# Rescheduling of the Hyena spectrum products, their sums, the inverse transforms and the gating within the projection slots of each layer

A Trainium2 kernel in raw Bass, reviewed for correctness before it was run.

## The reference

~~~python
import math
import jax
import jax.numpy as jnp
from jax import lax
import numpy as np
D_MODEL = 1024
BATCH = 1
SEQ = 256
DEPTH = 2
DEC_BATCH = 1
DEC_SEQ = 256
PAST_LEN = 128
GLA_HEADS = 4
GLA_DK = 64
GLA_DV = 128
GLA_KW = GLA_HEADS * GLA_DK
GLA_WIDTH = GLA_HEADS * GLA_DV
GLA_GATE_RANK = 16
GLA_GATE_TEMP = 16.0
GLA_CHUNK = 64
HY_WIDTH = D_MODEL - GLA_WIDTH
HY_ORDER = 2
HY_DIRS = 2
HY_SHORT = 3
HY_BANDS = 8
HY_EMB = 1 + 2 * HY_BANDS
HY_FFN = 64
HY_N_FILT = HY_ORDER * HY_DIRS * HY_WIDTH
HY_FAST_DECAY = 0.3
HY_SLOW_DECAY = 1.5
HY_DECAY_TARGET = 1e-2
D_FF = -(-8 * D_MODEL // (3 * 256)) * 256
NORM_EPS = 1e-6
IN_SIZES = (GLA_KW, GLA_KW, GLA_WIDTH, GLA_WIDTH, 2 * GLA_GATE_RANK, (HY_ORDER + 1) * HY_WIDTH)
IN_WIDTH = sum(IN_SIZES)
kernel_name = "hybrid_gla_hyena_encoder"
def rmsnorm(x, w):
    xf = x.astype(jnp.float32)
    y = xf * lax.rsqrt(jnp.mean(xf * xf, axis=-1, keepdims=True) + NORM_EPS)
    return (y * w.astype(jnp.float32)).astype(x.dtype)
def gla_chunk_scan(q, k, v, g):
    B, H, T, DK = q.shape
    DV = v.shape[-1]
    C = GLA_CHUNK
    NC = T // C
    def chunks(a):
        return jnp.moveaxis(a.reshape(B, H, NC, C, a.shape[-1]), 2, 0)
    qc, kc, vc, gc = chunks(q), chunks(k), chunks(v), chunks(g)
    bc = jnp.cumsum(gc, axis=-2)
    lower = jnp.tril(jnp.ones((C, C), dtype=bool))[:, :, None]
    def step(S, inp):
        qi, ki, vi, bi = inp
        o_inter = jnp.einsum('bhik,bhkv->bhiv', qi * jnp.exp(bi), S)
        diff = jnp.where(lower, bi[:, :, :, None, :] - bi[:, :, None, :, :], -jnp.inf)
        A = jnp.einsum('bhik,bhjk,bhijk->bhij', qi, ki, jnp.exp(diff))
        o = o_inter + jnp.einsum('bhij,bhjv->bhiv', A, vi)
        b_last = bi[:, :, -1:, :]
        S = jnp.exp(b_last[:, :, 0, :, None]) * S + jnp.einsum(
            'bhjk,bhjv->bhkv', ki * jnp.exp(b_last - bi), vi)
        return S, o
    S0 = jnp.zeros((B, H, DK, DV), jnp.float32)
    _, o = lax.scan(step, S0, (qc, kc, vc, bc))
    return jnp.moveaxis(o, 0, 2).reshape(B, H, T, DV)
def gla_group(q, k, v, r, g_lr, wg_f, bg_f, wg_b, bg_b, norm_w):
    B, T, _ = q.shape
    def heads(a, d):
        return a.reshape(B, T, GLA_HEADS, d).transpose(0, 2, 1, 3).astype(jnp.float32)
    qh = heads(q, GLA_DK) * (GLA_DK ** -0.5)
    kh = heads(k, GLA_DK)
    vh = heads(v, GLA_DV)
    lr_f, lr_b = jnp.split(g_lr, 2, axis=-1)
    def log_gate(z, w, b):
        return jax.nn.log_sigmoid(heads(z @ w + b, GLA_DK)) / GLA_GATE_TEMP
    g_f = log_gate(lr_f, wg_f, bg_f)
    g_b = log_gate(lr_b, wg_b, bg_b)
    rev = lambda a: jnp.flip(a, axis=2)
    o = gla_chunk_scan(qh, kh, vh, g_f) + rev(gla_chunk_scan(rev(qh), rev(kh), rev(vh), rev(g_b)))
    o = rmsnorm(o.transpose(0, 2, 1, 3), norm_w)
    return o.reshape(B, T, GLA_WIDTH).astype(r.dtype) * jax.nn.silu(r)
def short_conv_centred(u, w, b):
    T = u.shape[1]
    up = jnp.pad(u, ((0, 0), (1, 1), (0, 0)))
    return up[:, :T] * w[0] + up[:, 1:T + 1] * w[1] + up[:, 2:] * w[2] + b
def hyena_filters(L, w1, b1, freq1, w2, b2, freq2, w3):
    t = jnp.linspace(0.0, 1.0, L, dtype=jnp.float32)[:, None]
    pos_w = (2.0 * math.pi / L) * jnp.arange(L, dtype=jnp.float32)[:, None]
    bands = jnp.linspace(1e-4, HY_BANDS - 1.0, HY_BANDS, dtype=jnp.float32)
    feats = jnp.concatenate([t, jnp.cos(bands * pos_w), -jnp.sin(bands * pos_w)], axis=-1)
    feats = feats.astype(w1.dtype)
    hid = jnp.sin(freq1 * (feats @ w1 + b1))
    hid = jnp.sin(freq2 * (hid @ w2 + b2))
    filt = (hid @ w3).astype(jnp.float32).reshape(L, HY_ORDER, HY_DIRS, HY_WIDTH)
    max_decay = math.log(HY_DECAY_TARGET) / HY_FAST_DECAY
    min_decay = math.log(HY_DECAY_TARGET) / HY_SLOW_DECAY
    deltas = jnp.abs(jnp.linspace(min_decay, max_decay, HY_WIDTH, dtype=jnp.float32))
    filt = filt * jnp.exp(-t * deltas)[:, None, None, :]
    fwd, bwd = filt[:, :, 0], filt[:, :, 1]
    kern = jnp.concatenate([fwd, jnp.zeros_like(fwd[:1]), jnp.flip(bwd[1:], axis=0)], axis=0)
    return jnp.fft.rfft(kern, axis=0)
def fft_long_conv(u, k_freq, d):
    L = u.shape[1]
    uf = u.astype(jnp.float32)
    y = jnp.fft.irfft(jnp.fft.rfft(uf, n=2 * L, axis=1) * k_freq, n=2 * L, axis=1)[:, :L]
    return (y + uf * d.astype(jnp.float32)).astype(u.dtype)
def hyena_group(u, conv_w, conv_b, w1, b1, freq1, w2, b2, freq2, w3, skip, norm_w):
    u = short_conv_centred(u, conv_w, conv_b)
    v, x1, x2 = jnp.split(u, HY_ORDER + 1, axis=-1)
    k_freq = hyena_filters(u.shape[1], w1, b1, freq1, w2, b2, freq2, w3)
    z = x1 * fft_long_conv(v, k_freq[:, 0], skip[0])
    z = x2 * fft_long_conv(z, k_freq[:, 1], skip[1])
    return rmsnorm(z, norm_w)
def encoder_layer(x, norm_mix, w_in, gla_wg_f, gla_bg_f, gla_wg_b, gla_bg_b, gla_norm,
                  hy_conv_w, hy_conv_b, hy_w1, hy_b1, hy_freq1, hy_w2, hy_b2, hy_freq2, hy_w3,
                  hy_skip, hy_norm, w_out, norm_ffn, w_gate, w_up, w_down):
    h = rmsnorm(x, norm_mix)
    proj = jnp.einsum('btd,de->bte', h, w_in)
    q, k, v, r, g_lr, hy_in = jnp.split(proj, np.cumsum(IN_SIZES)[:-1].tolist(), axis=-1)
    o_gla = gla_group(q, k, v, r, g_lr, gla_wg_f, gla_bg_f, gla_wg_b, gla_bg_b, gla_norm)
    o_hy = hyena_group(hy_in, hy_conv_w, hy_conv_b, hy_w1, hy_b1, hy_freq1, hy_w2, hy_b2,
                       hy_freq2, hy_w3, hy_skip, hy_norm)
    x = x + jnp.einsum('bte,ed->btd', jnp.concatenate([o_gla, o_hy], axis=-1), w_out)
    h = rmsnorm(x, norm_ffn)
    ff = jax.nn.silu(h @ w_gate) * (h @ w_up)
    return x + ff @ w_down
def encoder_trunk(x, weights, norm_final):
    for layer in range(DEPTH):
        x = encoder_layer(x, *[w[layer] for w in weights])
    return rmsnorm(x, norm_final)
def setup_inputs(seed: int = 0) -> dict:
    key = jax.random.key(seed)
    keys = jax.random.split(key, 26)
    def nrm(i, shape, scale):
        return scale * jax.random.normal(keys[i], shape, jnp.float32)
    L = DEPTH
    return {
        'x_prompt': nrm(0, (BATCH, SEQ, D_MODEL), 1.0),
        'x_sample': nrm(1, (DEC_BATCH, DEC_SEQ, D_MODEL), 1.0),
        'norm_mix': 1.0 + nrm(2, (L, D_MODEL), 0.02),
        'w_in': nrm(3, (L, D_MODEL, IN_WIDTH), D_MODEL ** -0.5),
        'gla_wg_f': nrm(4, (L, GLA_GATE_RANK, GLA_KW), GLA_GATE_RANK ** -0.5),
        'gla_bg_f': nrm(5, (L, GLA_KW), 0.1),
        'gla_wg_b': nrm(6, (L, GLA_GATE_RANK, GLA_KW), GLA_GATE_RANK ** -0.5),
        'gla_bg_b': nrm(7, (L, GLA_KW), 0.1),
        'gla_norm': 1.0 + nrm(8, (L, GLA_DV), 0.02),
        'hy_conv_w': nrm(9, (L, HY_SHORT, (HY_ORDER + 1) * HY_WIDTH), 0.5),
        'hy_conv_b': nrm(10, (L, (HY_ORDER + 1) * HY_WIDTH), 0.02),
        'hy_w1': nrm(11, (L, HY_EMB, HY_FFN), HY_EMB ** -0.5),
        'hy_b1': nrm(12, (L, HY_FFN), 0.1),
        'hy_freq1': 1.0 + nrm(13, (L, HY_FFN), 0.02),
        'hy_w2': nrm(14, (L, HY_FFN, HY_FFN), HY_FFN ** -0.5),
        'hy_b2': nrm(15, (L, HY_FFN), 0.1),
        'hy_freq2': 1.0 + nrm(16, (L, HY_FFN), 0.02),
        'hy_w3': nrm(17, (L, HY_FFN, HY_N_FILT), 0.01),
        'hy_skip': nrm(18, (L, HY_ORDER, HY_WIDTH), 0.1),
        'hy_norm': 1.0 + nrm(19, (L, HY_WIDTH), 0.02),
        'w_out': nrm(20, (L, D_MODEL, D_MODEL), D_MODEL ** -0.5),
        'norm_ffn': 1.0 + nrm(21, (L, D_MODEL), 0.02),
        'w_gate': nrm(22, (L, D_MODEL, D_FF), D_MODEL ** -0.5),
        'w_up': nrm(23, (L, D_MODEL, D_FF), D_MODEL ** -0.5),
        'w_down': nrm(24, (L, D_FF, D_MODEL), D_FF ** -0.5),
        'norm_final': 1.0 + nrm(25, (D_MODEL,), 0.02),
    }
def reference(x_prompt, x_sample, norm_mix, w_in, gla_wg_f, gla_bg_f, gla_wg_b, gla_bg_b,
              gla_norm, hy_conv_w, hy_conv_b, hy_w1, hy_b1, hy_freq1, hy_w2, hy_b2, hy_freq2,
              hy_w3, hy_skip, hy_norm, w_out, norm_ffn, w_gate, w_up, w_down, norm_final):
    weights = (norm_mix, w_in, gla_wg_f, gla_bg_f, gla_wg_b, gla_bg_b, gla_norm,
               hy_conv_w, hy_conv_b, hy_w1, hy_b1, hy_freq1, hy_w2, hy_b2, hy_freq2, hy_w3,
               hy_skip, hy_norm, w_out, norm_ffn, w_gate, w_up, w_down)
    y_prompt = encoder_trunk(x_prompt, weights, norm_final)
    y_sample = encoder_trunk(x_sample, weights, norm_final)
    return (y_prompt, y_sample)
_drawn_inputs = setup_inputs
def setup_inputs(seed=0):
    import zlib
    import numpy as np
    out = dict(_drawn_inputs(seed))
    spreads = {}
    factors = {'gla_bg_f': 3.488,
     'gla_bg_b': 3.5,
     'gla_norm': 5.228,
     'hy_freq1': 3.156,
     'hy_freq2': 2.682,
     'hy_norm': 2.991,
     'norm_ffn': 2.913,
     'norm_final': 2.812}
    for name, (base, spread) in spreads.items():
        noise = np.random.default_rng([zlib.crc32(name.encode()), seed]).standard_normal(out[name].shape)
        drawn = base * np.exp(spread * noise) if base else spread * noise
        out[name] = jnp.asarray(drawn.astype(out[name].dtype))
    for name, factor in factors.items():
        out[name] = (out[name] * factor).astype(out[name].dtype)
    return out
~~~

## The kernel before

This version passed the check below.

Parts that the change does not touch are left out, as marked.

~~~python
import math
from contextlib import ExitStack
import numpy as np
import concourse.bass as bass
from concourse import mybir
F32 = mybir.dt.float32
F32R = mybir.dt.float32r
U8 = mybir.dt.uint8
ALU = mybir.AluOpType
ACT = mybir.ActivationFunctionType
P = 128
D_MODEL, SEQ, NSEQ, DEPTH = 1024, 256, 2, 2
TOK = SEQ * NSEQ
HEADS, DK, DV, RANK, TEMP = 4, 64, 128, 16, 16.0
HY, ORDERS = 512, 2
EMB, FFN_HY = 17, 64
D_FF = 2816
EPS = 1e-6
KT = D_MODEL // P
FT = D_FF // P
CT = HY // P
TT = TOK // P
HALF = D_MODEL // 2
U_GLR = 0
U_OUT = 25
U_FFN = U_OUT + KT
U_DOWN = U_FFN + 2 * FT
UNITS = U_DOWN + FT
RING, RAW = 3, 2
KINDS = (("glr", 0), ("q", 0), ("q", 1), ("k", 0), ("k", 1), ("v", 0), ("hv", 0), ("hv", 1), ("hv", 2), ("hv", 3),
         ("v", 1), ("x1", 0), ("x1", 1), ("x1", 2), ("x1", 3), ("v", 2), ("v", 3),
         ("x2", 0), ("x2", 1), ("x2", 2), ("x2", 3), ("r", 0), ("r", 1), ("r", 2), ("r", 3))
BRANCH = {"hv": 0, "x1": CT, "x2": 2 * CT}
EVACS = [sum(k in ("v", "r") for k, _ in KINDS[:t + 1]) for t in range(U_OUT)]
CONVS = [sum(k in BRANCH for k, _ in KINDS[:t + 1]) for t in range(U_OUT)]
GROUP = 3
OUT_BANKS = ((2, 3), (4, 5), (0, 1), (6, 7))
DOWN_BANKS = ((6, 7), (0, 1), (2, 3), (4, 5))
START_BANKS = ((0, 1), (2, 3), (6, 7), (4, 5))
FREE_BANKS = (0, 1, 6, 7)
LEVELS = (128, 64, 32, 16, 8, 4, 2, 1)
MASKED = (16, 8, 4, 2, 1)
BLOCK = 64
NEAR = 2 * MASKED[0]
STEPS = ((0,), (1, 2), (3, 4, 5), (6, 7))
STEP_OF = (0, 1, 1, 2, 2, 2, 3, 3)
PUTS = (0, 0, 0, 6)
FACT = 6
LA, FB = 2, 4
V_AT = {(7, 0): 0, (11, 1): 1, (16, 0): 2, (17, 0): 3}
T_AT = {(10, 0): 0, (12, 0): 1, (16, 1): 2, (19, 1): 3}
D_AT = {(10, 1): 0, (11, 0): 1, (15, 0): 2, (15, 1): 3, (18, 1): 4, (19, 0): 5, (21, 0): 6, (21, 1): 7}
B_AT = {(13, 0): 0, (14, 1): 1, (17, 1): 2, (18, 0): 3, (20, 0): 4, (20, 1): 5, (22, 1): 6, (23, 0): 7}
W3_AT = {(5, 0): (0, 0), (5, 1): (0, 1), (7, 1): (1, 0), (8, 0): (1, 1)}
S_AT = ({(6, 0): (0, 2), (6, 1): (2, 4), (8, 1): (4, 6), (9, 0): (6, 8)},
        {(0, 1): (0, 2), (1, 1): (2, 4), (2, 1): (4, 6), (3, 1): (6, 8)})
C_CW = 0
C_CB = C_CW + 3 * 12
C_GN = C_CB + 12
C_BG = C_GN + 1
C_HN = C_BG + HEADS
C_B1 = C_HN + CT
C_F1 = C_B1 + 1
C_B2 = C_F1 + 1
C_F2 = C_B2 + 1
C_Z = C_F2 + 1
C_MISC = C_Z + HEADS * P
C_W1 = C_MISC
C_W2 = C_W1 + FFN_HY
C_W3 = C_MISC + ORDERS * HY
N_PAR = C_W3 + ORDERS * HY
SKIP_ROW = 64
K_ID = 0
K_FEAT = K_ID + P + P // 2
K_DFT = K_FEAT + SEQ
K_INV = K_DFT + 4 * 2 * P
K_WIN = K_INV + 4 * P
N_CST = K_WIN + 2 * HY
COMPS = 4
F_NET1, F_NET2, F_W3A, F_W3B = 5, 8, 11, 14
def aside(g):
    n = g % UNITS
    if n in (U_FFN, U_FFN + 1):
        return n - U_FFN
    return n if n < 2 and g >= UNITS else None
RINGED = [g for g in range(DEPTH * UNITS) if aside(g) is None]
PLACE = {g: i for i, g in enumerate(RINGED)}
class Signal:
    def __init__(self, sem, per_layer):
        self.sem, self.per_layer = sem, per_layer
    def at(self, L, n):
        return L * self.per_layer + n
class Steps:
    def __init__(self, sem):
        self.sem, self.n = sem, 0
    def next(self):
        self.n += 1
        return self.n
def build(nc, x_d, units_d, par_d, cst_d, mask_d, gain_d, y_d):
    with ExitStack() as ctx:
        base = (nc.sbuf_base + 63) // 64 * 64
        place = [base]
        def sb(name, cols, dt=F32, at=None):
            size = cols * (1 if dt == U8 else 4)
            off = at
            if at is None:
                off = place[0]
                place[0] += (size + 31) // 32 * 32
            return nc.alloc_sbuf_tensor_at(name, [P, cols], dt, offset=off)
        def sem(name):
            return ctx.enter_context(nc.semaphore(name))
        x = sb("x", TT * D_MODEL)[:, :].rearrange("p (t d) -> p t d", t=TT)
        h_hi = sb("h_hi", KT * TOK, F32R)[:, :].rearrange("p (k t) -> p k t", k=KT)
        h_lo = sb("h_lo", KT * TOK, F32R)[:, :].rearrange("p (k t) -> p k t", k=KT)
        w_raw = sb("w_raw", RAW * 1024)[:, :].rearrange("p (r c) -> p r c", r=RAW)
        w_hi = sb("w_hi", RING * 1024, F32R)[:, :].rearrange("p (r c) -> p r c", r=RING)
        w_lo = sb("w_lo", RING * 1024, F32R)[:, :].rearrange("p (r c) -> p r c", r=RING)
# ... lines 118 to 126 left out
        ones = sb("ones", P)
        oss = sb("oss", HEADS * TT)
        u_tok = sb("u_tok", 2 * HY, at=xs_at)[:, :].rearrange("p (t c) -> p t c", t=2)
        prod = sb("prod", 2 * HY, at=xs_at + 8 * HY)[:, :].rearrange("p (r c) -> p r c", r=2)
# ... lines 131 to 152 left out
        spec_at = place[0]
        spec = sb("spec", COMPS * HY)[:, :].rearrange("p (f c) -> p f c", f=COMPS)
        assert place[0] <= nc.sbuf_usable_end, (place[0], nc.sbuf_usable_end)
        hid_hi = sb("hid_hi", FT * TOK, F32R, at=mix)[:, :].rearrange("p (f t) -> p f t", f=FT)
        hid_lo = sb("hid_lo", FT * TOK, F32R, at=mix + 4 * FT * TOK)[:, :].rearrange("p (f t) -> p f t", f=FT)
        net_at = u_at + 8 * 4 * TOK
        assert mix + 8 * FT * TOK <= net_at
        ab = [t.rearrange("p (t k) c -> p t k c", t=2) for t in (spec, u[:, 8:12])]
        arg = sb("arg", SEQ, at=net_at)
        turn = sb("turn", SEQ, at=net_at + 4 * SEQ)
# ... lines 163 to 182 left out
        inv = cst[:, K_INV:K_WIN].rearrange("p (f t) -> p f t", f=4)
        even_odd = ((prod[:, 0], prod[:, 1]), (spec[:, 0], spec[:, 1]))
        win = cst[:, K_WIN:N_CST].rearrange("p (t c) -> p t c", t=2)
        ps = ctx.enter_context(nc.psum_tensor("ps", [P, 8, TOK], F32))
# ... lines 187 to 218 left out
        o_ms = Signal(sem("s_o_ms"), 1)
        o_rms = Signal(sem("s_o_rms"), 1)
        o_inv = Signal(sem("s_o_inv"), 1)
        osc = Signal(sem("s_osc"), 4)
        otp = Signal(sem("s_otp"), 4)
# ... lines 224 to 290 left out
        def _(sp):
# ... lines 292 to 300 left out
            for L in range(DEPTH):
                for n in range(UNITS):
                    load_unit(L * UNITS + n)
                    if L == 0 and n == 0:
                        sp.dma_start(par[:, :], par_d[0]).then_inc(s_par, 16)
                    if L == 0 and n == 1:
                        sp.dma_start(mask_f, mask_d).then_inc(s_mask, 16)
                        sp.dma_start(cst[:, K_DFT:N_CST], cst_d[:, K_DFT:N_CST]).then_inc(s_dft, 16)
                    if n == U_OUT - 3:
                        sp.wait_ge(xsd.sem, xsd.at(2 * L + 1, 0))
                        sp.wait_ge(abp.sem, abp.at(L, 8))
                        sp.dma_start(gain[:, :], gain_d[2 * L + 1]).then_inc(s_gain, 16)
                    if n == U_FFN + 4 and L + 1 < DEPTH:
                        sp.wait_ge(normed.sem, normed.at(L, 8))
                        sp.dma_start(par[:, :], par_d[L + 1]).then_inc(s_par, 16)
# ... lines 316 to 325 left out
        def _(act):
# ... lines 327 to 359 left out
            def norm(b, nxt):
# ... lines 361 to 368 left out
                x_round(b, 0)
                if not b:
                    hi_unit(nxt)
                x_square(b, 2)
# ... lines 373 to 377 left out
                x_round(b, 3)
                if not b:
                    hi_unit(nxt + 1)
            def round_tile(L, n):
# ... lines 382 to 496 left out
            for L in range(DEPTH):
                for slot in range(U_OUT):
                    if L == 0 and (slot - 1, 1) in S_AT[L]:
                        filter_copy(L, *S_AT[L][slot - 1, 1])
                    factors(L, slot, False)
                    hi_unit(L * UNITS + slot + 2)
                    factors(L, slot, True)
                    if L == 0 and slot == 1:
                        sine_of(L, 0, hid1, FFN_HY)
                    if (slot - 1, 1) in V_AT:
# ... lines 507 to 517 left out
                    if slot == 21:
                        act.wait_ge(o_ms.sem, o_ms.at(L, 1))
                        nc.scalar.activation(oss[:, :], oss[:, :], ACT.Sqrt).then_inc(o_rms.sem, 1)
                    if slot == 22:
                        act.wait_ge(o_inv.sem, o_inv.at(L, 1))
                        for h in range(HEADS):
                            for n in range(TT):
                                k = TT * h + n
                                last = nc.scalar.activation(v_tok[:, h, n], v_tok[:, h, n], ACT.Copy, scale=oss[:, k:k + 1])
                            last.then_inc(osc.sem, 1)
                        hyena_square(L, 0)
# ... lines 529 to 538 left out
                    if slot in (2, 3):
                        shift_sums(L, slot - 2)
                    if L == 0 and slot == 3:
                        sine_of(L, 1, hid_a, P)
                    if slot in (6, 7):
                        shift_sums(L, slot - 4)
                    if L == 0 and (slot, 0) in S_AT[L]:
                        filter_copy(L, *S_AT[L][slot, 0])
                    for h in range(HEADS):
                        if slot == 4 * h + 8:
                            near_copy(L, h)
                    evacuate(L, slot)
                    if L and (slot, 1) in S_AT[L]:
                        filter_copy(L, *S_AT[L][slot, 1])
                round_tile(L, 2)
# ... lines 554 to 592 left out
        def _(pool):
# ... lines 594 to 606 left out
            def exponents(L, slot):
                hp = step_at(slot - 3)
                if not hp:
                    return
                h, p = hp
# ... lines 612 to 652 left out
        def _(v):
# ... lines 654 to 675 left out
            def x_diagonal(b, tt):
                v.wait_ge(xrt.sem, xrt.at(b, tt + 1))
                a = dve.next()
                nc.vector.reciprocal(rs[:, tt:tt + 1], rs[:, tt:tt + 1]).then_inc(dve.sem, 1)
                v.wait_ge(dve.sem, a)
                nc.vector.tensor_scalar(diag[:, tt % 2], ident, rs[:, tt:tt + 1], None, ALU.mult).then_inc(xdg.sem, 1)
            def x_scale(b, tt):
                v.wait_ge(xrt.sem, xrt.at(b, tt + 1))
                a = dve.next()
                nc.vector.reciprocal(rs[:, tt:tt + 1], rs[:, tt:tt + 1]).then_inc(dve.sem, 1)
                if tt == 0:
                    v.wait_ge(s_gain, 16 * (b + 1))
# ... lines 688 to 776 left out
                v.wait_ge(zmin.sem, zmin.at(L, h + 1))
                for s in range(NSEQ):
                    cols = slice(SEQ * s, SEQ * s + SEQ)
                    last = nc.vector.tensor_tensor_scan(cum[:, h, cols], zneg[:, h, cols], zlog[:, h, cols],
                                                        0.0, ALU.add, ALU.subtract)
                last.then_inc(scan.sem, 1)
            def scaled(L, slot):
                hp = step_at(slot - 4)
                if not hp:
                    return
                h, p = hp
                if p == 0:
                    v.wait_ge(qk.sem, qk.at(L, 3 + h // 2))
                for l in STEPS[p]:
                    s, n = LEVELS[l], lvl(h, l)
                    v.wait_ge(fact.sem, fact.at(L, n + 1))
                    nc.vector.tensor_tensor(split(ring[:, n % FACT], s), pairs(h, s), split(ps[:, FB + n % 2, :], s),
                                            ALU.mult).then_inc(xld.sem, 1)
            def put_levels(L, slot):
                hp = step_at(slot - 5)
                if not hp or hp[1] < 2:
                    return
                h, p = hp
                v.wait_ge(pair.sem, pair.at(L, 4 * h + p + 1))
                if p == 2:
                    v.wait_ge(big.sem, big.at(L, h + 1))
                done = 10 * h + PUTS[p]
                for l in STEPS[p]:
                    for way in range(2):
                        if done:
                            v.wait_ge(put.sem, put.at(L, done))
                        nc.vector.copy_predicated(
                            near, mask[:, l - 3, way].unsqueeze(1).to_broadcast([P, TT, NEAR]),
                            ps[:, LA + way, level_cols(l)].rearrange("p (n c) -> p n c", n=TT))\
                            .then_inc(put.sem, 1)
                        done += 1
            def short_conv(L, t):
                kind, i = KINDS[t]
                if kind not in BRANCH:
                    return
                c = BRANCH[kind] + i
                b = ps[:, t % 2, :].rearrange("p (s t) -> p s t", s=NSEQ)
                v.wait_ge(mid.sem, mid.at(L, CONVS[t]))
                a = dve.next()
                nc.vector.scalar_tensor_tensor(out=u_seq[:, c, :, 1:SEQ], in0=b[:, :, 0:SEQ - 1],
                                               scalar=par[:, C_CW + c:C_CW + c + 1], in1=u_seq[:, c, :, 1:SEQ],
                                               op0=ALU.mult, op1=ALU.add).then_inc(dve.sem, 1)
                v.wait_ge(dve.sem, a)
                nc.vector.scalar_tensor_tensor(out=u_seq[:, c, :, 0:SEQ - 1], in0=b[:, :, 1:SEQ],
                                               scalar=par[:, C_CW + 24 + c:C_CW + 25 + c],
                                               in1=u_seq[:, c, :, 0:SEQ - 1],
                                               op0=ALU.mult, op1=ALU.add).then_inc(conv.sem, 1)
            def products(L, n):
                o, d = n // 4, n % 2
                ur, ui = ps[:, 6, :], ps[:, 7, :]
                kr, ki = kf[:, o, 2 * d], kf[:, o, 2 * d + 1]
                re, im = spec[:, 2 * d], spec[:, 2 * d + 1]
                v.wait_ge(ufp.sem, ufp.at(L, n + 1))
                if n:
                    v.wait_ge(yfd.sem, yfd.at(L, n))
                nc.vector.tensor_tensor(re, ur, kr, ALU.mult)
                nc.vector.tensor_tensor(prod[:, 0], ui, ki, ALU.mult)
                nc.vector.tensor_tensor(prod[:, 1], ur, ki, ALU.mult)
                nc.vector.tensor_tensor(im, ui, kr, ALU.mult).then_inc(prd.sem, 1)
                v.wait_ge(prd.sem, prd.at(L, n + 1))
                nc.vector.tensor_tensor(re, re, prod[:, 0], ALU.subtract)
                nc.vector.tensor_tensor(im, im, prod[:, 1], ALU.add).then_inc(yfd.sem, 1)
                if d:
                    v.wait_ge(yfd.sem, yfd.at(L, n + 1))
                    for c in range(2):
                        nc.vector.tensor_tensor(even_odd[0][c], spec[:, c], spec[:, 2 + c], ALU.add)
                    for c in range(2):
                        last = nc.vector.tensor_tensor(even_odd[1][c], spec[:, c], spec[:, 2 + c], ALU.subtract)
                    last.then_inc(folded.sem, 1)
            def gating(L, n):
                o, s, b = n // 4, n // 2 % 2, n % 2
                v.wait_ge(conv.sem, conv.at(L, CONVS[KINDS.index((("x1", "x2")[o], 2 * b + 1))]))
                v.wait_ge(invp.sem, invp.at(L, n + 1))
                z = u[:, 4 * (o + 1) + 2 * b:4 * (o + 1) + 2 * b + 2, SEQ * s:SEQ * s + SEQ]
                z = z.rearrange("p c (t e) -> p c t e", e=2)
                nc.vector.tensor_tensor(z, ps[:, 6 + b, :].rearrange("p (c e t) -> p c t e", c=2, e=2), z, ALU.mult)\
                    .then_inc(gated.sem, 1)
            def o_sum(L, h):
                v.wait_ge(osq.sem, osq.at(L, h + 1))
                nc.vector.tensor_reduce(oss[:, TT * h:TT * h + TT].rearrange("p (b t) -> p b t", b=2),
                                        ps[:, LA:LA + 2, SEQ:2 * SEQ].rearrange("p b (t c) -> p b t c", t=2),
                                        mybir.AxisListType.X, ALU.add).then_inc(osum.sem, 1)
            def o_gate(L, h):
                v.wait_ge(otp.sem, otp.at(L, h + 1))
                v.wait_ge(evac.sem, evac.at(L, EVACS[U_OUT - HEADS + h]))
                nc.vector.scalar_tensor_tensor(out=silu_r[:, h], in0=ps[:, 2 + h, :], scalar=par[:, C_GN:C_GN + 1],
                                               in1=silu_r[:, h], op0=ALU.mult, op1=ALU.mult).then_inc(normed.sem, 1)
            norm(0)
            v.wait_ge(s_mask, 16)
            nc.vector.tensor_copy(mask.rearrange("p l d c -> p (l d c)"), mask_f).then_inc(s_pre0, 1)
            v.wait_ge(s_pre0, 1)
            v.wait_ge(s_par, 16)
            for L in range(DEPTH):
                for slot in range(U_OUT):
                    if L == 0 and slot == 0:
                        reduce_turn(L, 0, FFN_HY, net_bank(L, 0), C_B1, C_F1)
                    if L == 0 and slot == 2:
                        reduce_turn(L, 1, P, net_bank(L, 1), C_B2, C_F2)
                    if L == 0 and (slot - 1, 1) in W3_AT:
                        window(L, *W3_AT[slot - 1, 1])
                    if (slot - 1, 1) in D_AT:
                        products(L, D_AT[slot - 1, 1])
                    if slot:
                        short_conv(L, slot - 1)
                    if (slot - 1, 1) in B_AT:
                        gating(L, B_AT[slot - 1, 1])
                    put_levels(L, slot)
                    scaled(L, slot)
                    if slot == 1:
                        gate_parts(L)
                    if slot == 2:
                        gate_sums(L, 0)
                    if KINDS[slot][0] in ("q", "k"):
                        evacuate(L, slot)
                    if slot in (2, 4, 5):
                        gate_sums(L, max(1, slot - 2))
                    if L == 0 and slot == 4:
                        hidden_pair(L)
                    if L == 0 and (slot, 0) in W3_AT:
                        if slot == 5:
                            v.wait_ge(s_dft, 16)
                        window(L, *W3_AT[slot, 0])
                    for h in range(HEADS):
                        if slot == 4 * h + 9:
                            o_sum(L, h)
                    if slot == 21:
                        v.wait_ge(osum.sem, osum.at(L, HEADS))
                        nc.vector.tensor_scalar(oss[:, :], oss[:, :], 1.0 / DV, EPS, ALU.mult, ALU.add)\
                            .then_inc(o_ms.sem, 1)
                    if slot == 22:
                        v.wait_ge(o_rms.sem, o_rms.at(L, 1))
                        nc.vector.reciprocal(oss[:, :], oss[:, :]).then_inc(o_inv.sem, 1)
                    if slot == 24:
                        o_gate(L, 0)
                        o_gate(L, 1)
                        o_gate(L, 2)
                    if (slot, 0) in D_AT:
                        products(L, D_AT[slot, 0])
                    if (slot, 0) in B_AT:
                        gating(L, B_AT[slot, 0])
                o_gate(L, 3)
                v.wait_ge(stat.sem, stat.at(L, 2))
                nc.vector.tensor_scalar(rstd, ps[:, 6, :], 1.0 / HY, EPS, ALU.mult, ALU.add).then_inc(hy_ms.sem, 1)
                v.wait_ge(hy_ms.sem, hy_ms.at(L, 1))
                nc.vector.reciprocal(rstd, rstd).then_inc(hy_inv.sem, 1)
                v.wait_ge(hy_rms.sem, hy_rms.at(L, 1))
                for c in range(CT):
                    nc.vector.scalar_tensor_tensor(out=u[:, 8 + c], in0=u[:, 8 + c],
                                                   scalar=par[:, C_HN + c:C_HN + c + 1], in1=rstd,
                                                   op0=ALU.mult, op1=ALU.mult).then_inc(normed.sem, 1)
                norm(2 * L + 1)
                for f in range(FT):
                    v.wait_ge(s_unit, L * UNITS + U_FFN + 2 * f + 2)
                    v.wait_ge(gate.sem, gate.at(L, f + 1))
                    if f >= 2:
                        v.wait_ge(hlo.sem, hlo.at(L, f - 1))
                    nc.vector.tensor_tensor(hid[:, f % 2], ps[:, 3 + 2 * (f % 2), :], sg[:, f % 2], ALU.mult)\
                        .then_inc(hidn.sem, 1)
                    if L + 1 < DEPTH:
                        if f == F_NET1:
                            v.wait_ge(s_par, 16 * (L + 2))
                            reduce_turn(L + 1, 0, FFN_HY, net_bank(L + 1, 0), C_B1, C_F1)
                        if f == F_NET2:
                            reduce_turn(L + 1, 1, P, net_bank(L + 1, 1), C_B2, C_F2)
                        if f == F_NET2 + 1:
                            hidden_pair(L + 1)
                        if f == F_W3A:
                            window(L + 1, 0, 0)
                            window(L + 1, 0, 1)
                        if f == F_W3B:
                            window(L + 1, 1, 0)
                            window(L + 1, 1, 1)
                if L + 1 < DEPTH:
                    norm(2 * L + 2)
                else:
                    norm_final(2 * L + 2)
        @block.tensor
        def _(pe):
            def passes(out, g, k, act_hi, act_lo, start, stop):
                hi, lo = (w_tile(g, part)[:, P * k:P * k + P] for part in range(2))
                nc.tensor.matmul(out, hi, act_hi, start=start, stop=False)
                nc.tensor.matmul(out, hi, act_lo, start=False, stop=False)
                return nc.tensor.matmul(out, lo, act_hi, start=False, stop=stop)
            def rows(banks, g, act_hi, act_lo, start, stop):
                hi, lo = w_tile(g, 0), w_tile(g, 1)
                for n in range(2):
                    nc.tensor.matmul(ps[:, banks[n], :], act_hi, hi[:, half(n)], start=start, stop=False)
                    nc.tensor.matmul(ps[:, banks[n], :], act_hi, lo[:, half(n)], start=False, stop=False)
                for n in range(2):
                    last = nc.tensor.matmul(ps[:, banks[n], :], act_lo, hi[:, half(n)], start=False, stop=stop)
                return last
            def first_unit(b, g, bank, n):
                pe.wait_ge(s_lo, g + 1)
                cols = slice(SEQ * n, SEQ * n + SEQ)
                for k in range(KT):
                    if k % 4 == 0:
                        for tt in (2 * n, 2 * n + 1):
                            pe.wait_ge(xlo.sem, xlo.at(b, 2 * tt + k // 4 + 1))
                    last = passes(ps[:, bank, cols], g, k, h_hi[:, k, cols], h_lo[:, k, cols], k == 0, k == KT - 1)
                return last
            def x_turn(b, tt, release=False):
                pe.wait_ge(xdg.sem, xdg.at(b, tt + 1))
                for k in range(KT):
                    if k % 4 == 0:
# ... lines 986 to 988 left out
                    if k % 4 == 3:
                        t.then_inc(xt.sem, 1)
                    elif k == 0 and release:
                        t.then_inc(s_unit, 1)
            def net_one(L):
# ... lines 994 to 1000 left out
            def filters(L, o, t):
                w3 = par[:, C_W3 + o * HY:C_W3 + (o + 1) * HY]
                skip = par[:, C_MISC + o * HY:C_MISC + (o + 1) * HY]
                for k in range(2):
                    n = 2 * t + k
                    if L == 0 and t:
                        pe.wait_ge(abw.sem, abw.at(L, 4 * o + k + 1))
                    elif L == 0 and o:
                        pe.wait_ge(kfc.sem, kfc.at(L, 4))
                        pe.wait_ge(vtc.sem, vtc.at(L, 1))
# ... lines 1011 to 1125 left out
                for t in range(2):
                    for c in range(CT):
                        last = nc.tensor.transpose(ps[:, 6 + t, P * c:P * c + P],
                                                   u[:, 4 * o + c, SEQ * s + P * t:SEQ * s + P * t + P], ident)
                    last.then_inc(utp.sem, 1)
            def spectrum(L, n):
                i, d = divmod(n, 2)
                if d:
                    pe.wait_ge(prd.sem, prd.at(L, n))
                else:
                    pe.wait_ge(utc.sem, utc.at(L, 2 * i + 2))
                    if i:
                        pe.wait_ge(gated.sem, gated.at(L, 2 * i))
                for f in range(2):
                    for t in range(2):
                        last = nc.tensor.matmul(ps[:, 6 + f, :], dft[:, 2 * d + f, t], u_tok[:, t],
                                                start=t == 0, stop=t == 1)
                last.then_inc(ufp.sem, 1)
            def back(L, n):
                i, b = divmod(n, 2)
                pe.wait_ge(folded.sem, folded.at(L, i + 1))
                if i < 3:
                    pe.wait_ge(utc.sem, utc.at(L, 2 * i + 4))
                if i == 1:
                    pe.wait_ge(vtc.sem, vtc.at(L, HEADS))
                for c in range(2):
                    for e in range(2):
                        for f in range(2):
                            last = nc.tensor.matmul(ps[:, 6 + b, SEQ * c + P * e:SEQ * c + P * e + P],
                                                    even_odd[e][f][:, P * (2 * b + c):P * (2 * b + c) + P],
                                                    inv[:, 2 * e + f], start=f == 0, stop=f == 1)
                last.then_inc(invp.sem, 1)
            def sum_square(L, s):
                pe.wait_ge(sqd.sem, sqd.at(L, s + 1))
                pe.wait_ge(gated.sem, gated.at(L, 7))
                for c in range(CT):
                    last = nc.tensor.matmul(ps[:, 6, SEQ * s:SEQ * s + SEQ], ones[:, :], sq[:, s, c],
                                            start=c == 0, stop=c == CT - 1)
                last.then_inc(stat.sem, 1)
            def side(L, slot, at):
                if at == 1:
                    for h in range(HEADS):
                        if slot == 4 * h + 8:
                            attend(L, h)
                    hp = step_at(slot - 4)
                    if hp:
                        level_step(L, *hp)
                    if slot == 22:
                        turn_o(L, 0)
                        turn_o(L, 1)
                elif slot == 1:
                    low_rank_gates(L)
                if L == 0 and (slot, at) == (1, 1):
                    net_two(L)
                if L == 0 and (slot, at) in W3_AT:
                    filters(L, *W3_AT[slot, at])
                if (slot, at) in S_AT[L]:
                    filter_spectra(L, *S_AT[L][slot, at])
                if (slot, at) in V_AT:
                    turn_v(L, V_AT[slot, at])
                if (slot, at) in T_AT:
                    turn_tokens(L, T_AT[slot, at])
                if (slot, at) in D_AT:
                    spectrum(L, D_AT[slot, at])
                if (slot, at) in B_AT:
                    back(L, B_AT[slot, at])
                if (slot, at) == (23, 0):
                    turn_o(L, 2)
                    turn_o(L, 3)
                if (slot, at) == (23, 1):
                    if L == 0:
                        pe.wait_ge(s_ones, 1)
                    sum_square(L, 0)
                if (slot, at) == (24, 0):
                    sum_square(L, 1)
            for tt in range(TT - 1):
                x_turn(0, tt)
            for L in range(DEPTH):
                for t in range(U_OUT):
                    g = L * UNITS + t
                    if t == 0:
                        first_unit(2 * L, g, 0, 0)
                        x_turn(2 * L, TT - 1)
                        if L == 0:
                            pe.wait_ge(xlo.sem, xlo.at(0, 5))
                            net_one(0)
                        first_unit(2 * L, g, 0, 1).then_inc(s_unit, 1)
                        side(L, t, 0)
                        side(L, t, 1)
                        continue
                    pe.wait_ge(s_lo, g + 1)
                    if t >= 2:
                        kind = KINDS[t - 2][0]
                        if kind == "glr":
                            pe.wait_ge(glrt.sem, glrt.at(L, 1))
                        elif kind in BRANCH:
                            pe.wait_ge(conv.sem, conv.at(L, CONVS[t - 2]))
                        elif kind in ("q", "k"):
                            pe.wait_ge(qk.sem, qk.at(L, t - 2))
                        else:
                            pe.wait_ge(evac.sem, evac.at(L, EVACS[t - 2]))
                    for k in range(KT):
                        last = passes(ps[:, t % 2, :], g, k, h_hi[:, k], h_lo[:, k], k == 0, k == KT - 1)
                        if k == 3:
                            side(L, t, 0)
                    last.then_inc(s_unit, 1)
                    side(L, t, 1)
                b = 2 * L + 1
                for k in range(KT - GROUP):
                    g = L * UNITS + U_OUT + k
                    pe.wait_ge(s_lo, g + 1)
                    pe.wait_ge(alo.sem, alo.at(L, k + 1))
                    for tt in range(TT):
                        if k == 0 and tt < 2:
                            pe.wait_ge(normed.sem, normed.at(L, 2 * tt + 2))
                        if k == 0 and tt == 2:
                            pe.wait_ge(evac.sem, evac.at(L, EVACS[-1]))
                        if k == 0 and tt == 3:
                            pe.wait_ge(hy_ms.sem, hy_ms.at(L, 1))
                        a_hi, a_lo = (mg_hi[:, k], mg_lo[:, k]) if k < HEADS else (mh_hi[:, k - HEADS], mh_lo[:, k - HEADS])
                        last = rows(OUT_BANKS[tt], g, a_hi[:, tok(tt)], a_lo[:, tok(tt)], k == 0, False)
                    last.then_inc(s_unit, 1)
                for tt in range(TT):
                    for k in range(KT - GROUP, KT):
                        g = L * UNITS + U_OUT + k
                        if tt == 0:
                            pe.wait_ge(s_lo, g + 1)
                            pe.wait_ge(alo.sem, alo.at(L, k + 1))
                        last = rows(OUT_BANKS[tt], g, mh_hi[:, k - HEADS, tok(tt)], mh_lo[:, k - HEADS, tok(tt)], False,
                                    k == KT - 1)
# ... lines 1256 to 1262 left out
                for f in range(FT):
                    for j in range(2):
                        g = L * UNITS + U_FFN + 2 * f + j
                        if f == 0 and j == 0:
                            first_unit(b, g, 2, 0)
                            x_turn(b, TT - 1)
# ... lines 1269 to 1291 left out
                for f in range(FT - GROUP):
# ... lines 1293 to 1295 left out
                    for tt in range(TT):
                        if f == 0 and tt == 0 and L + 1 < DEPTH:
                            pe.wait_ge(abw.sem, abw.at(L + 1, 8))
                        if f == 0 and tt == 2:
                            pe.wait_ge(hidn.sem, hidn.at(L, FT))
                        last = rows(DOWN_BANKS[tt], g, hid_hi[:, f, tok(tt)], hid_lo[:, f, tok(tt)], f == 0, False)
                    last.then_inc(s_unit, 1)
                for tt in range(TT):
                    for f in range(FT - GROUP, FT):
# ... lines 1305 to 1312 left out
                        elif tt == TT - 1:
                            last.then_inc(s_unit, 1)
                    if tt in (1, 2) and L + 1 < DEPTH:
                        x_turn(b, tt - 1)
                if L + 1 < DEPTH:
                    x_turn(b, 2, release=True)
TURN_PARTS = (6.28125, 0.0019350051879882812, 3.019916050561733e-07)
PI_BELOW = 3.1415925
def constants():
# ... lines 1322 to 1327 left out
    dft = np.stack([np.cos(angle(f)), -np.sin(angle(f)), np.cos(angle(g)), np.sin(angle(g))])
    back = np.stack([dft[c, e::2].T for e in range(2) for c in range(2)]) * 2.0 / n
    dft = dft.reshape(COMPS, 2, P, P).transpose(2, 0, 1, 3).reshape(P, -1)
    back = back.transpose(1, 0, 2).reshape(P, -1)
    pos = np.linspace(0.0, 1.0, SEQ, dtype=np.float32)
    w = (np.float32(2.0 * math.pi / SEQ) * np.arange(SEQ, dtype=np.float32))[:, None]
# ... lines 1334 to 1339 left out
    mid[:EMB] = feats.T
    cst = np.concatenate([np.eye(P, P + P // 2), mid, dft, back, win], axis=1).astype(np.float32)
    masks = np.zeros((P, len(MASKED), 2, NEAR), np.float32)
    j, i = np.meshgrid(np.arange(P) % NEAR, np.arange(NEAR), indexing="ij")
# ... lines 1344 to 1350 left out
def pack_units(a, L):
# ... lines 1352 to 1355 left out
    cols = [np.tile(w_in[:, 1536:1568], (1, 4)) if kind == "glr" else w_in[:, first[kind] + P * i:first[kind] + P * i + P]
# ... lines 1357 to 1386 left out
def kernel(**inputs):
# ... lines 1388 to 1402 left out
    args = [nc.dram_tensor(n, v.shape, mybir.dt.from_np(v.dtype), kind="ExternalInput").ap()
            for n, v in arrays.items()]
    y = nc.dram_tensor("out_y", (TT, P, D_MODEL), F32, kind="ExternalOutput").ap()
# ... lines 1406 to 1410 left out
~~~

## The change

The change splits the Vector engine's spectrum work into `products`, the four multiplies that read PSUM, and `spectrum_sums`, the SBUF-only combination and even/odd fold. The sums can then run after the attention-level work of a slot instead of ahead of it. Inverse transforms 4 and 5, and 6 and 7, are issued as pairs together with their gatings. The reciprocal of the GLA norm moves to the head of slot 22, so that the Scalar engine can rescale the outputs earlier.

~~~diff
--- before.py
+++ after.py
@@ -49,9 +49,10 @@
 LA, FB = 2, 4
 V_AT = {(7, 0): 0, (11, 1): 1, (16, 0): 2, (17, 0): 3}
 T_AT = {(10, 0): 0, (12, 0): 1, (16, 1): 2, (19, 1): 3}
 D_AT = {(10, 1): 0, (11, 0): 1, (15, 0): 2, (15, 1): 3, (18, 1): 4, (19, 0): 5, (21, 0): 6, (21, 1): 7}
-B_AT = {(13, 0): 0, (14, 1): 1, (17, 1): 2, (18, 0): 3, (20, 0): 4, (20, 1): 5, (22, 1): 6, (23, 0): 7}
+B_AT = {(13, 0): (0,), (14, 1): (1,), (17, 1): (2,), (18, 0): (3,), (20, 1): (4, 5), (23, 0): (6, 7)}
+SUMS_AT = {11: 0, 12: 1, 15: 2, 16: 3, 19: 4, 20: 5, 21: 6, 22: 7}
 W3_AT = {(5, 0): (0, 0), (5, 1): (0, 1), (7, 1): (1, 0), (8, 0): (1, 1)}
 S_AT = ({(6, 0): (0, 2), (6, 1): (2, 4), (8, 1): (4, 6), (9, 0): (6, 8)},
         {(0, 1): (0, 2), (1, 1): (2, 4), (2, 1): (4, 6), (3, 1): (6, 8)})
 C_CW = 0
@@ -837,8 +838,11 @@
                 nc.vector.tensor_tensor(re, ur, kr, ALU.mult)
                 nc.vector.tensor_tensor(prod[:, 0], ui, ki, ALU.mult)
                 nc.vector.tensor_tensor(prod[:, 1], ur, ki, ALU.mult)
                 nc.vector.tensor_tensor(im, ui, kr, ALU.mult).then_inc(prd.sem, 1)
+            def spectrum_sums(L, n):
+                d = n % 2
+                re, im = spec[:, 2 * d], spec[:, 2 * d + 1]
                 v.wait_ge(prd.sem, prd.at(L, n + 1))
                 nc.vector.tensor_tensor(re, re, prod[:, 0], ALU.subtract)
                 nc.vector.tensor_tensor(im, im, prod[:, 1], ALU.add).then_inc(yfd.sem, 1)
                 if d:
@@ -878,16 +882,21 @@
                     if L == 0 and slot == 2:
                         reduce_turn(L, 1, P, net_bank(L, 1), C_B2, C_F2)
                     if L == 0 and (slot - 1, 1) in W3_AT:
                         window(L, *W3_AT[slot - 1, 1])
+                    if slot == 22:
+                        v.wait_ge(o_rms.sem, o_rms.at(L, 1))
+                        nc.vector.reciprocal(oss[:, :], oss[:, :]).then_inc(o_inv.sem, 1)
                     if (slot - 1, 1) in D_AT:
                         products(L, D_AT[slot - 1, 1])
                     if slot:
                         short_conv(L, slot - 1)
-                    if (slot - 1, 1) in B_AT:
-                        gating(L, B_AT[slot - 1, 1])
+                    for n in B_AT.get((slot - 1, 1), ()):
+                        gating(L, n)
                     put_levels(L, slot)
                     scaled(L, slot)
+                    if slot in SUMS_AT and (slot, 0) not in D_AT:
+                        spectrum_sums(L, SUMS_AT[slot])
                     if slot == 1:
                         gate_parts(L)
                     if slot == 2:
                         gate_sums(L, 0)
@@ -907,19 +916,20 @@
                     if slot == 21:
                         v.wait_ge(osum.sem, osum.at(L, HEADS))
                         nc.vector.tensor_scalar(oss[:, :], oss[:, :], 1.0 / DV, EPS, ALU.mult, ALU.add)\
                             .then_inc(o_ms.sem, 1)
-                    if slot == 22:
-                        v.wait_ge(o_rms.sem, o_rms.at(L, 1))
-                        nc.vector.reciprocal(oss[:, :], oss[:, :]).then_inc(o_inv.sem, 1)
                     if slot == 24:
                         o_gate(L, 0)
                         o_gate(L, 1)
                         o_gate(L, 2)
-                    if (slot, 0) in D_AT:
+                    if slot in SUMS_AT and (slot, 0) in D_AT:
+                        if slot in (11, 19):
+                            spectrum_sums(L, SUMS_AT[slot])
                         products(L, D_AT[slot, 0])
-                    if (slot, 0) in B_AT:
-                        gating(L, B_AT[slot, 0])
+                        if slot in (15, 21):
+                            spectrum_sums(L, SUMS_AT[slot])
+                    for n in B_AT.get((slot, 0), ()):
+                        gating(L, n)
                 o_gate(L, 3)
                 v.wait_ge(stat.sem, stat.at(L, 2))
                 nc.vector.tensor_scalar(rstd, ps[:, 6, :], 1.0 / HY, EPS, ALU.mult, ALU.add).then_inc(hy_ms.sem, 1)
                 v.wait_ge(hy_ms.sem, hy_ms.at(L, 1))
@@ -1186,10 +1196,10 @@
                 if (slot, at) in T_AT:
                     turn_tokens(L, T_AT[slot, at])
                 if (slot, at) in D_AT:
                     spectrum(L, D_AT[slot, at])
-                if (slot, at) in B_AT:
-                    back(L, B_AT[slot, at])
+                for n in B_AT.get((slot, at), ()):
+                    back(L, n)
                 if (slot, at) == (23, 0):
                     turn_o(L, 2)
                     turn_o(L, 3)
                 if (slot, at) == (23, 1):
~~~

## The check

The check is the build for the chip, then a run in the instruction-level simulator with its race detector on. The run must end, and the outputs must be finite and agree with the reference within bounds. The ways it can end:

A. it passes
B. a data race: two accesses to the same memory (SBUF, PSUM or DRAM) that nothing orders, a PSUM bank conflict among them
C. a semaphore race: a wait that different increments can meet, or an increment or clear that is not ordered with a wait and can change what the wait sees
D. deadlock or hang: instructions wait on each other for ever, whether the build finds the cycle, the simulator stops, or the run times out
E. NaN or inf turns up in an output or on the way
F. wrong values: finite, but they differ from the reference by more than the check allows
G. a read of memory that was never written or still holds another tile's data, or an access out of bounds
H. the build refuses the kernel: no space, an operand or instruction that the hardware rules do not allow, or a check of the builder such as low-precision accumulation
I. the chip stops the program with an error

## The review, before the run

**Order of products and sums (highest risk).** Walking the Vector loop with the new tables:
- Slot 11 runs P0, S0, P1, and slot 12 runs S1.
- Slot 15 runs P2, S2, and slot 16 runs P3, S3.
- Slot 19 runs P4, S4, P5, and slot 20 runs S5.
- Slot 21 runs P6, S6, and slot 22 runs P7, S7.

Each of the eight indices appears once, strictly alternating. Every `(slot, 0)` key of `D_AT` (11, 15, 19, 21) is in `SUMS_AT`, so no product is dropped. `prd`, `yfd` and `folded` still rise by 8, 8 and 4 per layer.

**`spec` and `prod`.** S_n reads what P_n wrote behind `v.wait_ge(prd.sem, prd.at(L, n + 1))`. P_n overwrites `prod` behind `yfd.at(L, n)`, which S_{n-1} increments. The `prd` wait matters because the Trainium skill (VectorE: DVE Perf Modes) says that the DRAIN between Vector ops does not make a read-after-write safe.

The fold waits for `yfd.at(L, n + 1)` before it overwrites `prod`. The next even product overwrites operands that `back` reads. It waits for `ufp`, and the PE issues that spectrum after both `back` calls: backs 4 and 5 at (20, 1), spectrum 6 at (21, 0). Visible Vector work between P_n and its sum (`short_conv`, `put_levels`, `scaled`) touches neither buffer. `window` writes `spec` only in slots 5 to 8 or in the FFN.

**PSUM banks 6 and 7.** The Trainium skill (PSUM — Partial Sum Buffer) makes overlapping engine accesses to one bank and quadrant an error.
- Back 4 writes bank 6 and back 5 writes bank 7. Both wait for `utc.at(L, 8)` and `folded` 3, so the token copies and P5 are finished with the banks.
- Gating 4 may read bank 6 while back 5 writes bank 7, which is a different bank.
- Spectrum 6 waits for `gated.at(L, 6)`, which covers gatings 4 and 5.
- Backs 6 and 7 wait for `folded` 4, which follows P7's reads.
- `sum_square(L, 0)` reuses bank 6 after `gated` 7, which is gating 6.

**Gating inputs.** Gating 5 needs `conv` 12. `short_conv(L, 20)` runs earlier in slot 21 on the same engine. Gatings 6 and 7 at the end of slot 23 follow it easily. Gating order stays 0 to 7, so the counts in `gated` keep their meaning.

**Deadlock.**
- Back 0 at PE (13, 0) needs S1 in Vector slot 12. Before S1, that slot needs from other engines only `mid` of unit 11, the pair from PE (11, 1) and the factors. None needs back 0.
- Back 2 at (17, 1) needs S3 in slot 16, whose Vector prefix stops at PE (15, 1).
- Backs 4 and 5 at (20, 1) need S5 in slot 20. `put_levels(20)` needs the last `level_step` at (19, 1), already issued. `attend` precedes the backs at (20, 1).
- Backs 6 and 7 at (23, 0) need S7 in slot 22, which needs spectrum 7 at (21, 1).
- Vector slot 21 waits for `invp` 5 and 6 from (20, 1), before spectrum 6 asks for `gated` 6. No cycle.

**Moved reciprocal.** It waits for `o_rms` from ACT slot 21, which waits for `o_ms` from Vector slot 21. That wait now sits ahead of P7, but nothing visible on ACT before the Sqrt needs P7 or S7. ACT slot 22 then waits for `o_inv`, and `turn_o` at (22, 1) for `osc`. The chain runs forward.

**Types and numerics.** All three uses shown of `B_AT` iterate over tuples. Operations, operands and accumulation order are unchanged. No allocation is added.

**Least trusted place.** The parts left out are the waits in `turn_tokens`, `turn_v` and `hyena_square`, and the placement of `sq`. If the first two waited on `yfd` instead of `prd`, the later sums would still come in time: S1, S3 and S5 depend on nothing issued after those calls. `hyena_square(L, 0)` sees the same `gated` count of 6 from Vector slot 21 as before.

Chances: A 93%, B 2%, C 1%, D 2%, E 0.3%, F 1%, G 0.3%, H 0.3%, I 0.1%.

Forecast: A.

## The result

The version passed the check. It also gave the right result on a Trainium2 chip.

## An earlier try

An earlier version of this change deadlocked:

~~~text
DeadlockException: Deadlock detected!
simulate(): machine quiescent with 56 timeline(s) still parked — deadlock:
  core 0 I-160: parked on SemWait { wait: SyncWait { sync_type: semaphore, id: 115, ant_name: Some("s_lo"), wait_mode: sem_ge_imm, wait_value: Some(25), wait_reg: None }, receive_overhead_ns: 0 }
  core 0 I-2386: parked on SemWait { wait: SyncWait { sync_type: semaphore, id: 114, ant_name: Some("s_hi"), wait_mode: sem_ge_imm, wait_value: Some(25), wait_reg: None }, receive_overhead_ns: 35 }
  core 0 I-2388: parked on DeviceAcquire { device: Engine { engine: Pool, component: WAIT_STAGE }, role: OTHER, parts: DeviceParts { mask: 65535, mode: 0 } }
  core 0 I-2390: parked on DeviceAcquire { device: Engine { engine: Pool, component: WAIT_STAGE }, role: OTHER, parts: DeviceParts { mask: 65535, mode: 0 } }
  core 0 I-2392: parked on DeviceAcquire { device: Engine { engine: Pool, component: WAIT_STAGE }, role: OTHER, parts: DeviceParts { mask: 65535, mode: 0 } }
  core 0 I-2394: parked on DeviceAcquire { device: Engine { engine: Pool, component: WAIT_STAGE }, role: OTHER, parts: DeviceParts { mask: 65535, mode: 0 } }
[cut]
~~~

From that version to this one:

~~~diff
--- before.py
+++ after.py
@@ -877,22 +877,18 @@
             v.wait_ge(s_par, 16)
             for L in range(DEPTH):
                 for slot in range(U_OUT):
                     if L == 0 and slot == 0:
                         reduce_turn(L, 0, FFN_HY, net_bank(L, 0), C_B1, C_F1)
                     if L == 0 and slot == 2:
                         reduce_turn(L, 1, P, net_bank(L, 1), C_B2, C_F2)
                     if L == 0 and (slot - 1, 1) in W3_AT:
                         window(L, *W3_AT[slot - 1, 1])
-                    if slot == 21:
-                        v.wait_ge(osum.sem, osum.at(L, HEADS))
-                        nc.vector.tensor_scalar(oss[:, :], oss[:, :], 1.0 / DV, EPS, ALU.mult, ALU.add)\
-                            .then_inc(o_ms.sem, 1)
                     if slot == 22:
                         v.wait_ge(o_rms.sem, o_rms.at(L, 1))
                         nc.vector.reciprocal(oss[:, :], oss[:, :]).then_inc(o_inv.sem, 1)
                     if (slot - 1, 1) in D_AT:
                         products(L, D_AT[slot - 1, 1])
                     if slot:
                         short_conv(L, slot - 1)
                     for n in B_AT.get((slot - 1, 1), ()):
                         gating(L, n)
@@ -911,18 +907,22 @@
                     if L == 0 and slot == 4:
                         hidden_pair(L)
                     if L == 0 and (slot, 0) in W3_AT:
                         if slot == 5:
                             v.wait_ge(s_dft, 16)
                         window(L, *W3_AT[slot, 0])
                     for h in range(HEADS):
                         if slot == 4 * h + 9:
                             o_sum(L, h)
+                    if slot == 21:
+                        v.wait_ge(osum.sem, osum.at(L, HEADS))
+                        nc.vector.tensor_scalar(oss[:, :], oss[:, :], 1.0 / DV, EPS, ALU.mult, ALU.add)\
+                            .then_inc(o_ms.sem, 1)
                     if slot == 24:
                         o_gate(L, 0)
                         o_gate(L, 1)
                         o_gate(L, 2)
                     if slot in SUMS_AT and (slot, 0) in D_AT:
                         if slot in (11, 19):
                             spectrum_sums(L, SUMS_AT[slot])
                         products(L, D_AT[slot, 0])
                         if slot in (15, 21):
~~~

## Which parts matter

Each of these was run through the same check:

- the change without its part at lines 882 to 882 (from `if (slot - 1, 1) in D_AT:`) of the kernel before: deadlocked ("DeadlockException: Deadlock detected! / simulate(): machine quiescent with 46 timeline(s) still parked — deadlock: /   core 0 I-162: parked on SemWait { wait: SyncWait { sync_type: semaphore, id: 115, ant_name: Some("s_lo"), wait_mode: sem_ge_imm, wait_value: Some(26), wait_reg: None }, receive_overhead_ns: 0 }")
- the change without its part at lines 911 to 913 (from `if slot == 22:`) of the kernel before: failed with a data race ("RaceCondition: Single-core race (core 0) / WRITE(oss_63) without proper synchronization with prior op READ(oss_63) which is Activation instruction #199, but this WRITE is only synchronized with Activation instructions through #196. / Prior Instruction I-947 : ACT Activation wait:S[s_o_inv]>=1 out=[dt.float32@v_tok_76_set:[[2048, 128], [1, 128]]] in=[dt.float32@v_tok_76_set:[[2048, 128], [1, 128]], 0, dt.float32@oss_63_set:[[16, 128], [1, 1]], 0] func=ActivationFunctionType.Copy ")

## Why

**The GLA norm chain on `oss` is the part that the runs with something left out or misplaced test.** In Vector slot 21, `o_sum(L, h)` for h = 3 comes first (4·3 + 9 = 21). The `tensor_scalar` that raises `o_ms` follows it. ACT slot 21 waits for `o_ms`, takes the Sqrt and raises `o_rms`. The head of Vector slot 22 waits for `o_rms`, takes the reciprocal and raises `o_inv`. ACT slot 22 waits for `o_inv` before it scales `v_tok`. Every link points to the same slot or an earlier one, and a link within the Vector engine points to earlier code.

**The earlier try broke one link of that chain.**
- The waiter, `v.wait_ge(osum.sem, osum.at(L, HEADS))`, stood at the head of slot 21.
- The holder, `o_sum(L, 3)`, stood later in the same slot on the same engine.
- In layer 0 the target is 4, and only slots 9, 13 and 17 had issued an `o_sum`. The Vector engine therefore waited for its own later instruction.
- The printed diff to this version moves only that block, so the run decides the point.
- The waits for 25 on `s_lo` and `s_hi` fit ACT stopping in slot 21, if those counters rise once per unit. ACT reaches unit 24 through `hi_unit(L * UNITS + slot + 2)` only in slot 22.

**The reciprocal must run exactly once.**
- Without the inserted part there is no reciprocal, because the old one is still deleted. `o_inv` never rises, ACT slot 22 waits for ever, and the run deadlocked. The printed wait is now 26, one unit further, as expected if ACT has passed `hi_unit` of slot 22.
- Without the deletion there are two. The second waits only for `o_rms`, which is already met, so nothing holds its write to `oss` behind ACT's scale reads. The tool reported exactly that: "WRITE(oss_63) without proper synchronization with prior op READ(oss_63)". By the code it would also invert the values back and raise `o_inv` a second time; the run shows only the race.

**Products and sums alternate P0, S0 … P7, S7.**
- S_n waits with `v.wait_ge(prd.sem, prd.at(L, n + 1))`.
- For n > 0, P_n waits with `v.wait_ge(yfd.sem, yfd.at(L, n))`, which S_{n-1} raises.
- The branches `if slot in (11, 19)` and `if slot in (15, 21)` keep this order inside a slot. Swapping them would block the Vector engine on itself. In slot 11, P1 would wait for `yfd` 1 ahead of S0. In slot 15, S2 would wait for `prd` 3 ahead of P2 (not run).

**The fold's buffers are held by the PE.** `prod` and `spec` feed `back` through `even_odd`. The next even product overwrites them only after `ufp`. The PE raises `ufp` with a spectrum issued after both backs: backs 4 and 5 at (20, 1), spectrum 6 at (21, 0).

**The paired backs use separate banks.** `ps[:, 6 + b, :]` puts back 4 in bank 6 and back 5 in bank 7. Spectrum 6 waits for `gated.at(L, 6)`, so both gatings have read their banks before it writes. Gating 5 needs twelve convolutions, and `short_conv(L, 20)` precedes it in Vector slot 21. Had spectrum 6 come ahead of the pair in PE order, it would have waited for gatings of backs not yet issued (not run).

**What is not settled.** Both part-removal runs touch only the reciprocal's move. The `SUMS_AT` split and the pairing in `B_AT` were not run apart, so their account rests on the code. Several waits, such as those in `turn_tokens` and `hyena_square`, lie in lines left out. No timing is shown.

## On a chip

A simulator pass by itself does not show the result under a chip's real timing; here that gap is closed as far as the result states, since the version also gave the right result on a Trainium2 chip. The Trainium skill (VectorE: DVE Perf Modes) says that a same-engine read-after-write with no wait can read stale data on silicon, and the code guards the products and sums with the `prd` and `yfd` waits. Nothing shown says how many chip runs were made.

## The review in hindsight

The forecast was right. Two steps decided it. One was the slot-by-slot listing of the products and sums, "Each of the eight indices appears once, strictly alternating." The other was the tracing of the moved reciprocal, "The chain runs forward."

The second step was right, and it stopped short of one link, which the change leaves where it was. The review began that chain at "`o_ms` from Vector slot 21" and did not follow it one link further back, to `osum.at(L, HEADS)` and `o_sum(L, 3)` in the same slot. The earlier try failed at that link. The code shows the answer: 4·3 + 9 is 21, and the `osum` wait comes after that loop.

The review also examined the move mainly as a question of deadlock. It did not say that the reciprocal now runs exactly once per layer. It named ACT's wait for `o_inv`, but did not say that this wait orders the write to `oss` ahead of ACT's scale reads. A leftover copy would have raced, as the second run with a part left out shows.

Its least trusted place was the waits left out of the listing. The failing runs shown all broke around the `oss` chain, but they moved or left out nothing else, so they do not test that place.

## What to carry to other kernels

When a wait is moved earlier in an in-order engine's stream, find the last increment that it counts, and check that the same engine does not issue that increment further down. Follow the chain back past the first semaphore, to the reduction that feeds it. When an in-place operation is moved, count that it runs exactly once: a missing copy starves its waiter, and a leftover copy can write a buffer that another engine is already reading.
